# A change to a kernel

A Trainium2 kernel in raw Bass. Each change is traced through the code before it is run; then its result is given, and at the end why.

## The inputs

From the reference program:

~~~python
D_MODEL = 1024
BATCH = 1
SEQ = 256
DEPTH = 2
DH = 64
QBLK = 128
NSA_HEADS = 8
NSA_GROUPS = 2
NSA_R = NSA_HEADS // NSA_GROUPS
L_CMP = 32
D_CMP = 16
CMP_HIDDEN = 128
L_SLC = 64
N_SEL = 8
WINDOW = 512
MLA_HEADS = 4
MLA_NOPE = 64
MLA_ROPE = 32
MLA_V = 64
MLA_Q_LORA = 384
MLA_KV_LORA = 128
ROPE_THETA = 10000.0
FOX_HEADS = 4
XA_HEADS = 4
MEM_LEN = 256
D_FF = 4 * D_MODEL
T5_BUCKETS = 32
T5_MAX_DIST = 128
NSA_W = NSA_HEADS * DH
NSA_KV = NSA_GROUPS * DH
MLA_W = MLA_HEADS * MLA_V
FOX_W = FOX_HEADS * DH
XA_W = XA_HEADS * DH
IN_SIZES = (NSA_W, NSA_KV, NSA_KV, NSA_KV, NSA_KV, NSA_KV, NSA_KV, 3 * NSA_HEADS,
            MLA_Q_LORA, MLA_KV_LORA, MLA_ROPE,
            FOX_W, FOX_W, FOX_W, FOX_HEADS)
N_IN = sum(IN_SIZES)
DN_ALPHA = (2 * DEPTH) ** 0.25
DN_BETA = (8 * DEPTH) ** -0.25
LN_EPS = 1e-5
RMS_EPS = 1e-6
NEG = -1e30
FORCE = 1e4
BRANCH_W = D_MODEL // 2
N_BRANCHES = 3
POOL_WINDOWS = (2, 4, 8, 16)
POOL_GROUPS = 4
RET_HEADS = 4
RET_CHUNK = 128
def setup_inputs(seed=0):
    out = dict(first_inputs(seed))
    for name, value in second_inputs(seed + 1).items():
        if name != "x":
            out[name + "_2"] = value
    return out
def setup_inputs(seed=0):
    import zlib
    import numpy as np
    out = dict(_drawn_inputs(seed))
    spreads = {}
    factors = {'cmp_pe': 6.588,
     'mla_q_norm': 8.0,
     'mla_kv_norm': 8.0,
     'b_ada_2': 4.66,
     'pool_scale_2': 3.999,
     'ret_norm_g_2': 6.827,
     'rwkv_w2_2': 7.319,
     'rwkv_a0_2': 7.826,
     'rwkv_k_k_2': 3.738,
     'rwkv_k_a_2': 3.877,
     'rwkv_ln_w_2': 7.105,
     'rwkv_ln_b_2': 43.423}
    for name, (base, spread) in spreads.items():
        noise = np.random.default_rng([zlib.crc32(name.encode()), seed]).standard_normal(out[name].shape)
        drawn = base * np.exp(spread * noise) if base else spread * noise
        out[name] = __import__('jax').numpy.asarray(drawn.astype(out[name].dtype))
    for name, factor in factors.items():
        out[name] = (out[name] * factor).astype(out[name].dtype)
    return out
~~~

## The kernel

This version passes the check below. Parts that the changes do not touch are left out, as marked.

~~~python
import collections
from contextlib import ExitStack
import numpy as np
import concourse.bass as bass
from concourse import mybir
F32 = mybir.dt.float32
I32 = mybir.dt.int32
F32R = mybir.dt.float32r
ALU = mybir.AluOpType
ACT = mybir.ActivationFunctionType
AX = mybir.AxisListType.X
L = 2
NEG = -1e30
ALPHA = float(4 ** 0.25)
PW = 2048
RAW, SPLIT = 3, 2
EH = float(np.exp(-0.5))
def offsets(items):
    table, at = {}, 0
# ... lines 20 to 62 left out
PLAN = [(l, key, NARROW.get(key, PW)) for part in (FIRST, SECOND) for l in range(L) for key in part.split()]
PIECE = {(l, key): n for n, (l, key, width) in enumerate(PLAN)}
# ... lines 65 to 69 left out
    l, key, width = PLAN[n]
    if key in WINDOWED:
        return key in POOL_LOW
    return key[0] in "hbo" and key != "h0_0" or key == "rw0" or (key, l) == ("rw6", 1)
def ahead(n):
    l, key, width = PLAN[n]
    if key in ("misc", "fq", "fk", "fv", "xq", "xo", "dn3_3") or key[0:2] in ("rw", "rq", "rk", "rv", "rg", "pg", "wg") \
# ... lines 77 to 88 left out
    def now(self):
        return self.sem, self.n
    def mark(self, *name):
        self.table[name if len(name) > 1 else name[0]] = (self.sem, self.n)
# ... lines 93 to 102 left out
    def wait_ge(self, sem, n):
        if self.met.get(id(sem), 0) < n:
            self.met[id(sem)] = n
            self.e.wait_ge(sem, n)
# ... lines 107 to 118 left out
    def take(self, w, *name, keep=False):
        b = self.order.pop(0)
        for sem, n in self.freed.get(self.held[b], {}).values():
            w.wait_ge(sem, n)
        self.held[b] = name
        self.where[name] = b
        if not keep:
            self.order.append(b)
        return self.tiles[b]
    def give(self, *name):
        self.order.append(self.where[name])
    def __getitem__(self, name):
        return self.tiles[self.where.get(name, 0)]
    def free(self, name, at):
        self.freed.setdefault(name, {})[id(at[0])] = at
def v(ap, **k):
    names = list(k)
    return ap.rearrange("p (" + " ".join(names) + ") -> p " + " ".join(names), **{a: b for a, b in k.items() if b})
def f32(a):
    return a.bitcast(F32)
class Mem:
    def __init__(self, nc, ctx):
# ... lines 141 to 144 left out
            return [v(stack.enter_context(nc.sbuf_tensor(name + h, [128, n], F32R))[:, :], **dims) for h in "hl"]
        self.ring = ctx.enter_context(nc.sbuf_tensor("ring", [128, RAW, PW], F32))
        self.parts = [[ctx.enter_context(nc.sbuf_tensor(f"part{i}{h}", [128, PW], F32R))[:, :] for h in "hl"]
                      for i in range(SPLIT)]
        self.X = pair(ctx, "X", k=8, n=256)
        self.cg = cg = sb(ctx, "cg", CGN)
        G = lambda n: cg[:, CGO[n][0]:CGO[n][1]]
        self.ident, self.blk, self.ui, self.negh, self.one, self.valid = (
            G(n) for n in ("ident", "blk", "ui", "negh", "one", "valid"))
        self.hsel = v(G("hsel"), c=4, h=8)
        x = sb(ctx, "x", 2048)
        self.x3 = v(x, t=2, c=1024)
        self.small = sb(ctx, "small", 160)
        self.adac = sb(ctx, "adac", 48)
        self.ci = sb(ctx, "ci", 16)
# ... lines 160 to 164 left out
        self.cst = v(sb(ctx, "cst", 36 * L), l=L, c=36)
        s1 = ExitStack()
        S = lambda n, c: sb(s1, n, c)
        self.hid = hid = S("hid", 6144)
        self.xTr = v(hid[:, 4096:6144], k=8, n=256)
        self.toep = v(hid[:, 2048:4096], h=8, k=256)
# ... lines 171 to 173 left out
        self.bias = v(S("bias", 2048), h=8, k=256)
# ... lines 175 to 180 left out
        self.mg = v(rows, k=8, n=256)
# ... lines 182 to 198 left out
        self.A1 = pair(s1, "A", k=8, n=256)
        self.raws = [S("raw0", 512), S("raw1", 512)]
# ... lines 201 to 208 left out
        self.Pr = [S(f"Pr{i}", 512) for i in range(3)]
# ... lines 210 to 218 left out
        self.xk = v(self.K4.rearrange("p t h d -> p (t h d)")[:, 0:512], c=2, n=256)
        s1.close()
        s2 = ctx.enter_context(ExitStack())
        S = lambda n, c: sb(s2, n, c)
        self.c2 = c2 = S("c2", C2O["dm"][0])
# ... lines 224 to 226 left out
        self.v2b = S("v2b", 1024)
        self.grow = S("grow", 1024)
# ... lines 229 to 258 left out
class Zone:
    def __init__(self, Z):
        z = lambda a, n: Z[:, a * 512:(a + n) * 512]
        self.rq3, self.rv3, self.rk3, self.u3 = (v(z(2 * i, 2), t=2, c=512) for i in range(4))
        self.xs = v(z(10, 4), t=2, c=1024)
        self.turn = [z(14, 1), z(15, 1)]
        self.ee = v(z(10, 2), c=4, n=256)
        self.praw = z(12, 2)[:, 0:514].rearrange("p (c n) -> p c n", c=2)
        self.wa = z(14, 1)[:, 0:256]
        self.n8 = z(15, 1)[0:8, 0:256]
        self.qTr = v(z(8, 2), h=4, n=256)
# ... lines 270 to 281 left out
def attention_units(kind):
    if kind == "n":
        return [(f"n{bi}", i, p) for bi in range(2) for i in range(2) for p in range(4)]
    return [(kind, i, p) for i in range(2) for p in range(2)]
# ... lines 286 to 307 left out
PROJ_T = {"fq": "fq", "fk": "fk", "q0": "nq0", "q1": "nq1", "ks": "kskw"}
PROJ_N = {"misc": "misc", "fv": "fv", "cq0": "cq0", "cq1": "cq1", "vs": "vsvw"}
VECTOR_OUT = ("fq", "fv", "cq1", "q1", "vs")
class Jobs:
    def __init__(self, names, run):
        self.left, self.run, self.over = list(names), run, set()
    def fill(self):
        if self.left:
            name = self.left.pop(0)
            self.run(name)
            self.over.add(name)
    def need(self, *names):
        while not self.over.issuperset(names):
            self.fill()
    def rest(self):
        while self.left:
            self.fill()
class Engines:
    def __init__(self, nc, ctx, A, out):
        sem = lambda n: ctx.enter_context(nc.semaphore(n))
        self.A, self.out = A, out
        self.mem = Mem(nc, ctx)
        self.psum = Psum([ctx.enter_context(nc.psum_tensor(f"ps{i}", [128, 512], F32)) for i in range(8)])
# ... lines 331 to 337 stand in the diff
        self.restart()
    def restart(self):
        self.psum.restart()
        self.tensor = Signal(self.sems["tensor"], self.done)
# ... lines 342 to 344 left out
    def raw(self, n):
# ... lines 346 to 348 left out
def tensor_program(w, K):
    e, M, P, ps, at, done = w.e, K.mem, K.tensor, K.psum, K.at, K.done
    ident, ui, X = M.ident, M.ui, M.X
    def mm(o, a, b, st, sp):
        return e.matmul(o, a, b, start=st, stop=sp)
    def mm3(o, a, b, st, sp):
        mm(o, a[0], b[0], st, False)
        mm(o, a[0], b[1], False, False)
        return mm(o, a[1], b[0], False, sp)
    def turn(o, a):
        return e.transpose(o, a, ident[0:a.shape[0], 0:a.shape[0]])
    def weights(l, key):
        n = PIECE[l, key]
        if key.startswith(PLAIN):
            w.wait_ge(*at["piece", n])
            return K.raw(n)
        w.wait_ge(*at["low", n, 0])
        w.wait_ge(*at["low", n, 1])
        return K.part(n)
    def gemmT(l, name, key, xT, x_at, widths=(128, 128), nk=8, k0=0, ncol=256, col0=0, frees=True):
        n = PIECE[l, key]
        hl = [v(h[:, 0:nk * ncol], k=nk, c=ncol) for h in weights(l, key)]
# ... lines 371 to 381 left out
    def gemmN(l, name, key, xT, x_at, ncol=256):
        n = PIECE[l, key]
        hl = [v(h, k=8, c=ncol) for h in weights(l, key)]
        t = ps.take(w, name, l)
        for i in range(2):
            for k in range(8):
                w.wait_ge(*at[x_at + (k // 2,)])
                last = mm3(t[:, i * 256:i * 256 + ncol], [h[:, k, i * 128:(i + 1) * 128] for h in xT],
# ... lines 390 to 395 stand in the diff
            for step in x_at[c // 4]:
                w.wait_ge(*at[step])
            for m in range(2):
# ... lines 399 to 411 stand in the diff
        tok = slice(i * 128, (i + 1) * 128)
        if kind[0] == "n":
            r = slice(64 * (h // 4), 64 * (h // 4) + 64)
# ... lines 415 to 444 left out
        nt, S = key_tiles(u), M.Sr[slot(l, u)]
# ... lines 446 to 462 left out
    def attention(l, units, fill):
        for t in range(len(units) + 2):
            if t >= 2:
                turn_weights(l, units[t - 2])
            if t < len(units):
                scores(l, units[t])
            fill()
            if t >= 2:
                weigh(l, units[t - 2])
# ... lines 472 to 559 left out
    def mixer(l):
# ... lines 561 to 592 left out
        for c in range(0, 8, 2):
# ... lines 594 to 596 left out
            for m in range(2):
                for i in range(2):
                    a, q, _ = srcs[c + m]
                    last = turn(t[:, (m * 2 + i) * 128:(m * 2 + i + 1) * 128], a[:, i, q * 128:(q + 1) * 128])
            last.then_inc(*P("OT", c // 2, l))
        for bq in (1, 2):
            for j in range(4):
                gemmT(l, ("br", bq, j), f"br{bq + 1}", M.A1, ("OT", l), nk=2, k0=2 + 2 * bq, ncol=1024, col0=256 * j,
                      frees=j == 3)
# ... lines 606 to 620 stand in the diff
        for m in range(2):
# ... lines 622 to 654 stand in the diff
    for l in range(L):
# ... lines 656 to 658 left out
    P.mark("first block")
# ... lines 660 to 703 left out
        for _ in range(4):
# ... lines 705 to 728 left out
        for src, n in ((M.bt, "bN"), (M.kt, "kN")):
# ... lines 730 to 901 left out
    for l in range(L):
# ... lines 903 to 908 left out
        P.mark("end2", l)
        jobs.rest()
        P.mark("PR read", l)
        for j in range(4):
# ... lines 913 to 919 stand in the diff
    X, x3, xh3, small, ui = M.X, M.x3, M.xh3, M.small, M.ui
# ... lines 921 to 923 left out
    def split_to(n):
        while state["split"] <= min(n, len(PLAN) - 1):
            m = state["split"]
            state["split"] += 1
            if m in SPLIT_NO and not low_on_pool(m):
                raw, (hi, lo), c = K.raw(m), K.part(m), PLAN[m][2] // 2
                for h in range(2):
                    w.wait_ge(*at["hi", m, h])
                    e.tensor_tensor(lo[:, h * c:h * c + c], raw[:, h * c:h * c + c], f32(hi[:, h * c:h * c + c]),
                                    ALU.subtract).then_inc(*V("low", m, h))
    def use(l, key):
        split_to(ahead(PIECE[l, key]))
    def bank(*name):
        w.wait_ge(*done[name if len(name) > 1 else name[0]])
        return ps[name]
    def low(raw, hl, *name):
        return e.tensor_tensor(hl[1], raw, f32(hl[0]), ALU.subtract).then_inc(*V(*name))
# ... lines 941 to 962 stand in the diff
        w.wait_ge(*at["rstd", name, l])
        e.scalar_tensor_tensor(out=s[:, 0:1], in0=s[:, 26:27], scalar=-1.0, in1=s[:, 31:32], op0=ALU.mult,
                               op1=ALU.mult).then_inc(*V("shift", name, l))
        for h in range(2):
            c = slice(512 * h, 512 * h + 512)
            if n == 0:
                w.wait_ge(*at["mem", l, 0])
            else:
                w.wait_ge(*done["T", f"ln{n - 1}", l, 3])
                w.wait_ge(*at["x", f"ln{n - 1}", l])
            e.tensor_scalar(xh3[:, 0, c], x3[:, 0, c], s[:, 24:25], s[:, 30:31], ALU.subtract,
                            ALU.mult).then_inc(*V("xh", 0, h, name, l))
    def norm_turned(l, n):
        name = f"ln{n}"
        lo = V1N * l
        g = M.v1[:, lo + V1O["lng"][0] + 8 * n:lo + V1O["lng"][0] + 8 * n + 8]
        b = M.v1[:, lo + V1O["lnb"][0] + 8 * n:lo + V1O["lnb"][0] + 8 * n + 8]
        after("v1")
        turned(("T", name, l), ("X", name, l), g, b, M.raws)
    def turned(src, dst, g, b, raws):
# ... lines 983 to 1002 stand in the diff
        a, b = M.rt[:, 0, 0:nh], M.rt[:, 1, 0:nh]
        w.wait_ge(*V.now())
        e.tensor_tensor(a, s4, rc[:, i, :].unsqueeze(1).unsqueeze(1).to_broadcast([128, nh, 2, 16]), ALU.mult).then_inc(*V())
        e.tensor_tensor(b, s4, rs[:, i, :].unsqueeze(1).unsqueeze(1).to_broadcast([128, nh, 2, 16]), ALU.mult).then_inc(*V())
# ... lines 1007 to 1029 left out
    def soften(l, u):
# ... lines 1031 to 1035 left out
        S, b = M.Sr[slot(l, u)][:, :, 0:nk], v(t[:, :], j=2, k=256)[:, :, 0:nk]
        scale = float(96 ** -0.5) if u[0] == "m" else 0.125
# ... lines 1038 to 1044 left out
        e.tensor_reduce(column(M.nmv, u), S, AX, ALU.max, negate=True).then_inc(*V("max", u, l))
    def close(l, u):
        kind, i, _ = u
# ... lines 1048 to 1069 left out
    def attention(l, units, fill):
        for t in range(len(units) + 2):
            if t >= 2 and t % 3:
                turned_weights(l, units[t - 2])
            if t < len(units):
                soften(l, units[t])
            fill()
            if t >= 2 and closes(units[t - 2]):
                close(l, units[t - 2])
# ... lines 1079 to 1162 left out
                e.tensor_copy(M.bias[:, 2 * i:2 * i + 2, :], bank("bias", i)[:, :]).then_inc(*V("bias", i))
# ... lines 1164 to 1232 left out
        e.tensor_tensor(v(M.xtmp, h=8, d=64), v(t[:, :], h=8, d=64), ri.unsqueeze(2).to_broadcast([128, 8, 64]),
                        ALU.mult).then_inc(*V())
# ... lines 1235 to 1237 left out
    def mixer(l):
# ... lines 1239 to 1277 left out
        for bq in (1, 2, 0):
            for j in range(4):
# ... lines 1280 to 1290 left out
                else:
                    tmp = M.Pr[k % 2]
# ... lines 1293 to 1296 left out
                    e.tensor_tensor(m, m, tmp, ALU.add).then_inc(*V("merged", bq, j, l))
# ... lines 1298 to 1301 left out
        for j in range(4):
            use(l, f"mix{j}")
            if j == 0:
                w.wait_ge(*at["memhi", l])
                low(M.memT, M.A1, "mem", l, 0)
                for q in range(1, 4):
                    V.mark("mem", l, q)
            if (l, j) == (0, 0):
# ... lines 1310 to 1316 stand in the diff
        use(l, "xv")
        t = bank("xv", l)
# ... lines 1319 to 1322 left out
        attention(l, attention_units("x"), lambda: None)
        w.wait_ge(*at["xOThi", l])
# ... lines 1325 to 1333 stand in the diff
        small_, cs, tmp = small, M.cs, M.Pr[0]
        after("pos")
# ... lines 1336 to 1357 left out
        w.wait_ge(*V.now())
        e.tensor_scalar(rr, rr, -1.0, float(np.pi / 2), ALU.mult, ALU.add).then_inc(*V("turned angles"))
# ... lines 1360 to 1369 stand in the diff
        e.tensor_scalar(c[:, 16:24], c[:, 16:24], 0.25, None, ALU.mult).then_inc(*V())
        e.tensor_scalar(c[:, 24:28], second_vectors(l, "w0"), 0.5, None, ALU.mult).then_inc(*V())
        e.tensor_scalar(c[:, 28:32], second_vectors(l, "a0"), 0.5, None, ALU.mult).then_inc(*V())
        e.tensor_scalar(c[:, 32:36], second_vectors(l, "ka"), -1.0, 1.0, ALU.mult, ALU.add).then_inc(*V("cst", l))
    def mlp(l):
        for g in range(4):
            for j in range(4 * g, 4 * g + 4):
                use(l, f"up{j}")
                raw = M.raws[j % 2]
                hv = v(raw, c=2, n=256)
# ... lines 1380 to 1409 stand in the diff
            return
        w.wait_ge(*at["rows", 2, l])
        for i, h in ((1, 0), (1, 1), (0, 1)):
            c = slice(512 * h, 512 * h + 512)
            w.wait_ge(*at["xh", i, h, "ln2", l])
            e.tensor_tensor(x3[:, i, c], xh3[:, i, c], M.rows[:, c], ALU.mult).then_inc(*V())
# ... lines 1416 to 1432 left out
    def rms(first):
        if first:
            q4 = v(small[:, 36:40], i=2, h=2)
            w.wait_ge(*at["squares"])
            e.tensor_tensor(sc2[:, 2:4], q4[:, :, 0], q4[:, :, 1], ALU.add).then_inc(*V())
            w.wait_ge(*V.now())
# ... lines 1439 to 1445 stand in the diff
        w.wait_ge(*V.now())
        return e.scalar_tensor_tensor(out=sc2[:, 2:4], in0=sc2[:, 2:4], scalar=1e-6, in1=mv[:, :, 1], op0=ALU.add, op1=ALU.add)
# ... lines 1448 to 1514 left out
        c_ = M.cst[:, l, :]
# ... lines 1516 to 1728 left out
    for l in range(L):
# ... lines 1730 to 1742 left out
            merge(l, 2, hf)
# ... lines 1744 to 1761 stand in the diff
    for i in range(2):
        e.scalar_tensor_tensor(out=x3[:, i, :], in0=x3[:, i, :], scalar=sc2[:, 4 + i:5 + i], in1=M.fgr, op0=ALU.mult,
                               op1=ALU.mult).then_inc(*V("out", i))
def scalar_program(w, K):
    e, M, S, ps, at, done = w.e, K.mem, K.scalar, K.psum, K.at, K.done
    X, x3, xh3, small = M.X, M.x3, M.xh3, M.small
    state = {"split": 0}
    def act(o, a, f, **k):
        return e.activation(o, a, f, **k)
    def copy(o, a):
        return e.activation(o, a, ACT.Copy)
    def split_to(n):
        while state["split"] <= min(n, len(PLAN) - 1):
            m = state["split"]
            state["split"] += 1
            if m in SPLIT_NO:
                raw, hi, c = K.raw(m), K.part(m)[0], PLAN[m][2] // 2
# ... lines 1779 to 1785 left out
    def bank(*name):
        w.wait_ge(*done[name if len(name) > 1 else name[0]])
        return ps[name]
# ... lines 1789 to 1791 left out
    def layernorm(l, n):
# ... lines 1793 to 1796 left out
        else:
            w.wait_ge(*done["T", f"ln{n - 1}", l, 3])
            w.wait_ge(*at["x", f"ln{n - 1}", l])
        for h in range(2):
            c = slice(512 * h, 512 * h + 512)
# ... lines 1802 to 1818 stand in the diff
        b = M.v1[:, lo + V1O["lnb"][0] + 8 * n:lo + V1O["lnb"][0] + 8 * n + 8]
        w.wait_ge(*at["v1"])
        turned(("T", f"ln{n}", l), ("X", f"ln{n}", l), g, b, M.raws)
    def turned_weights(l, u):
        t = bank("pT", u, l)
        old = three_before(l, u)
        if old:
            w.wait_ge(*done["pv", old[0], old[1]])
        c = 2 * key_tiles(u) * 128
        copy(M.Pr[slot(l, u)][:, 0:c], t[:, 0:c]).then_inc(*S("pT", u, l))
# ... lines 1829 to 1839 left out
    def attention(l, units, fill):
        for t in range(len(units) + 2):
            if t >= 2 and t % 3 == 0:
                turned_weights(l, units[t - 2])
            if t < len(units):
                exponentials(l, units[t])
            fill()
# ... lines 1847 to 1849 left out
        act(az, az, ACT.Exp, scale=-1.0).then_inc(*S())
        w.wait_ge(*at["cg"])
        w.wait_ge(*S.now())
        act(az, az, ACT.Ln, bias=M.one).then_inc(*S("softplus", l))
# ... lines 1854 to 1954 left out
    def cross(l):
# ... lines 1956 to 1963 left out
        copy(M.A1[0][:, 0:2, :], v(bank("xOT", l)[:, :], c=2, n=256)).then_inc(*S("xOThi", l))
# ... lines 1965 to 1967 left out
    def mlp(l):
        for g in range(4):
            for j in range(4 * g, 4 * g + 4):
                use(l, f"up{j}")
# ... lines 1972 to 1978 stand in the diff
                copy(M.A1[0][:, 2 * (j % 4):2 * (j % 4) + 2, :], hv).then_inc(*S("hhi", j, l))
            for j in range(4):
                use(l, f"dn{j}_{g}")
                if (l, g, j) == (0, 1, 0):
                    w.wait_ge(*at["angles"])
                    act(M.cs[:, 1], v(M.Pr[0][:, 0:128], t=2, d=64), ACT.Sin).then_inc(*S())
                    w.wait_ge(*at["turned angles"])
                    act(M.cs[:, 0], v(M.Pr[0][:, 128:256], t=2, d=64), ACT.Sin).then_inc(*S("cs"))
# ... lines 1987 to 2034 left out
    def prepare(l, jobs):
# ... lines 2036 to 2043 left out
        c_ = M.cst[:, l, :]
# ... lines 2045 to 2084 left out
        act(ee, M.cu, ACT.Exp, scale=-1.0).then_inc(*S("e-", l))
# ... lines 2086 to 2090 left out
        for n, dst in (("bN", M.bN), ("kN", M.kN)):
# ... lines 2092 to 2131 left out
def gpsimd_program(w, K):
    e, M, G, ps, at, done, A, here = w.e, K.mem, K.gpsimd, K.psum, K.at, K.done, K.A, K.here
    x3, xh3, small, sc2 = M.x3, M.xh3, M.small, M.sc2
# ... lines 2135 to 2152 left out
    def job1(l, name):
        key = PROJ_T.get(name) or PROJ_N.get(name) or {"h0": "w1k", "h1": "w1v", "up": "uq"}.get(name, name)
        if (l, key) in PIECE:
# ... lines 2156 to 2169 left out
    def mixer(l):
# ... lines 2171 to 2176 left out
        if l == 0:
# ... lines 2178 to 2181 left out
            src = bass.AP(tensor=row.tensor, offset=row.offset, ap=[[1, 128], [512, 8], [1, 256]])
            e.dma_start(M.toep, src).then_inc(*here["toep"]("toep"))
        for _ in range(6):
            jobs.fill()
        w.wait_ge(*at["cvar", l])
        root(small[:, 36:40], small[:, 36:40], 4).then_inc(*G("crstd", l))
        jobs.rest()
        for b in (2, 3, 0, 1):
            use(l, f"br{b}")
        w.wait_ge(*at["merged", l])
# ... lines 2192 to 2211 stand in the diff
        mixer(l)
        layernorm(l, 0)
        use(l, "xk")
        use(l, "xv")
        norm_rows(l, 0)
        use(l, "xq")
# ... lines 2218 to 2226 stand in the diff
    w.wait_ge(*at["rows", 2, L - 1])
    w.wait_ge(*at["xh", 0, 0, "ln2", L - 1])
    e.tensor_tensor(x3[:, 0, 0:512], xh3[:, 0, 0:512], M.rows[:, 0:512], ALU.mult).then_inc(*G())
    w.wait_ge(*G.now())
    e.tensor_tensor(x3[:, 0, 0:512], x3[:, 0, 0:512], M.rows[:, 1024:1536], ALU.add).then_inc(*G("x", 0, 0, "fast"))
# ... lines 2232 to 2240 left out
        for src, n in ((Z.rq3, "rq"), (Z.rk3, "rk")):
# ... lines 2242 to 2266 left out
    for l in range(L):
# ... lines 2268 to 2279 left out
        for _ in range(5):
            jobs.fill()
        w.wait_ge(*at["bt a", l])
        c_, ka = M.cst[:, l, 32:36], V2N * l + V2O["ka"][0]
# ... lines 2284 to 2323 left out
def sync_program(w, K):
    e, M, at, done, A, here = w.e, K.mem, K.at, K.done, K.A, K.here
    state = {"piece": 0}
    def load_to(n):
        while state["piece"] <= min(n, len(PLAN) - 1):
            m = state["piece"]
            state["piece"] += 1
            if m >= RAW:
                if m - RAW in SPLIT_NO:
                    w.wait_ge(*at["low", m - RAW, 1])
                else:
                    w.wait_ge(*done["piece", m - RAW])
            l, key, width = PLAN[m]
            e.dma_start(K.raw(m), A["w"][PK[l, key], :, 0:width]).then_inc(*here[f"piece{m % RAW}"]("piece", m))
    def load(name, dst, src, *step):
        e.dma_start(dst, src).then_inc(*here[name](*(step or (name,))))
# ... lines 2340 to 2350 left out
    for l in range(L):
        load_to(PIECE[l, "fv"] + 2)
        if l == 0:
            load("x", M.x3, A["x"])
# ... lines 2355 to 2367 stand in the diff
        for n in ("ar a", "e-", "kd", "bt a"):
            w.wait_ge(*at[n, l])
        load("late", M.late, A["c2"][:, C2O["dm"][0]:C2N], "late", l)
    load_to(PIECE[L - 1, "out2"])
    w.wait_ge(*done["end2", L - 1])
# ... lines 2373 to 2380 left out
def build(nc, A, out):
    with ExitStack() as ctx:
        K = Engines(nc, ctx, A, out)
        for program in (tensor_program, vector_program, scalar_program, gpsimd_program, sync_program):
            program(Port(Count()), K)
        K.at, K.done = ({k: a for k, a in t.items() if a[0] is not None} for t in (K.at, K.done))
# ... lines 2387 to 2389 left out
        def _(e):
            tensor_program(Port(e), K)
        @block.vector
        def _(e):
            vector_program(Port(e), K)
        @block.scalar
        def _(e):
            scalar_program(Port(e), K)
        @block.gpsimd
        def _(e):
            gpsimd_program(Port(e), K)
        @block.sync
        def _(e):
            sync_program(Port(e), K)
def constants():
    f = np.float32
    P = 128
    p = np.arange(P)
    cg = np.zeros((P, CGN), f)
    def put(arr, table, name, val):
        arr[:, table[name][0]:table[name][1]] = np.asarray(val, f).reshape(val.shape[0], -1) if hasattr(val, "shape") else val
# ... lines 2411 to 2447 left out
    c2 = np.zeros((P, C2N), f)
# ... lines 2449 to 2469 left out
        M = ((j[:, None] <= i[None, :]) & (j[:, None] > i[None, :] - w)) / np.minimum(i + 1, w)[None, :] \
# ... lines 2471 to 2477 left out
def host_layout(I):
    cg, c1, c2, oh = constants()
# ... lines 2480 to 2484 left out
    def put(l, key, m):
        a = kc(m)
        W[PK[(l, key)], :, 0:a.shape[1]] = a
# ... lines 2488 to 2492 left out
    v2b = np.zeros((L, 128, 1024), f)
    cat = lambda *a: np.concatenate(a, axis=1)
    for l in range(L):
# ... lines 2496 to 2500 left out
        for key, c in (("cmpk", wi[:, nkc]), ("cmpv", wi[:, nvc])):
# ... lines 2502 to 2508 left out
        put(l, "w1k", I["cmp_w1"][l, 0]); put(l, "w1v", I["cmp_w1"][l, 1])
        for b in range(3):
            for j in range(4):
                put(l, f"g{b}_{j}", I["w_gate"][l][:, b * 1024 + j * 256:b * 1024 + (j + 1) * 256])
# ... lines 2513 to 2527 stand in the diff
        for n, key in enumerate(("u", "pg", "rq", "rk", "rv", "rg")):
            for j in range(2):
                put(l, f"{key}{j}", w2[:, r[n] + j * 256:r[n] + (j + 1) * 256])
# ... lines 2531 to 2556 left out
        for n, key in (("w0", "rwkv_w0_2"), ("a0", "rwkv_a0_2"), ("kk", "rwkv_k_k_2"), ("ka", "rwkv_k_a_2"),
                       ("lnw", "rwkv_ln_w_2"), ("lnb", "rwkv_ln_b_2")):
# ... lines 2559 to 2569 left out
def kernel(**inputs):
# ... lines 2571 to 2575 left out
    A = {}
    for k, a in arrays.items():
        A[k] = nc.dram_tensor(f"in_{k}", a.shape, _mybir.dt.from_np(a.dtype), kind="ExternalInput").ap()
# ... lines 2579 to 2583 left out
~~~

## The check

Each version is built for the chip and then run in the instruction-level simulator with its race detector on. The run must end, and the outputs must be finite and agree with the reference within bounds. A version can fail by a data race, a semaphore race, a deadlock, NaN or inf, wrong values, a read of memory that it has not written, or a refusal by the build. The simulator fills memory that was never written with NaN and refuses most reads of bytes that still belong to an earlier tile. The race detector takes semaphore waits and drains, with what follows from them, as order. Queue order serves between TensorE's matmuls and transposes, except in the row-tile case below; on another engine it does not order a compute instruction's write after an earlier compute instruction's read, whatever the distance. It also counts as data races, when nothing orders them, two engines on one PSUM bank and 32-partition quadrant, reads included; two matmuls from different row tiles of one tiling mode into one bank and quadrant; and two Pool instructions in which different Q7 cores both read or both write the same 16 partitions, the cores being counted from each operand's start partition. A wait on an engine's compute instruction covers its earlier compute instructions. Most reads of SBUF or PSUM bytes last written under another tensor's name are refused, padding included.

## Change 1, to the kernel above

~~~diff
--- before.py
+++ after.py
@@ -331,7 +331,7 @@
         self.scr = nc.dram_tensor("scr", (8, 512), F32, kind="Internal").ap()
         self.sems = {n: sem(n + "_done") for n in ("tensor", "vector", "scalar", "gpsimd")}
         arrivals = ["xT0", "xT1", "cg", "c", "v2", "pos", "freq", "c1", "v1", "oh", "x", "memT", "late", "fg", "rows",
-                    "c2", "v2b", "scr", "toep", "out0", "out1", "ada0", "ada1"] + [f"piece{i}" for i in range(RAW)]
+                    "c2", "v2b", "scr", "toep", "out0", "out1", "ada0", "ada1", "ada2"] + [f"piece{i}" for i in range(RAW)]
         self.sems |= {n: sem(n + "_here") for n in arrivals}
         self.at = collections.defaultdict(lambda: (None, 0))
         self.done = collections.defaultdict(lambda: (None, 0))
@@ -390,6 +390,34 @@
                            [h[:, k, :] for h in hl], k == 0, k == 7)
         last.then_inc(*P(name, l))
         P.mark("piece", n)
+    def wide(l, name, key, j, xT, x_at, first=True, last=True):
+        ch, kh = j // 2, j % 2
+        hl = [v(h, k=4, c=512) for h in weights(l, key)]
+        for i in range(2):
+            t = ps.take(w, name, i, ch, l, keep=True) if first and kh == 0 else ps[name, i, ch, l]
+            for k in range(4):
+                w.wait_ge(*at[x_at + ((4 * kh + k) // 2,)])
+                m = mm3(t[:, :], [h[:, 4 * kh + k, i * 128:(i + 1) * 128] for h in xT], [h[:, k, :] for h in hl],
+                        first and kh == 0 and k == 0, last and kh == 1 and k == 3)
+            if last and kh == 1:
+                m.then_inc(*P(name, i, ch, l))
+                ps.give(name, i, ch, l)
+        if not (last and kh == 1):
+            m.then_inc(*P())
+        P.mark("piece", PIECE[l, key])
+    def ada(l, j):
+        if j == 0:
+            ps.take(w, "ada", l, keep=True)
+            w.wait_ge(*at["c act"])
+        t, o = ps["ada", l], 2048 * (j % 3)
+        w.wait_ge(*at["ada", l, j])
+        for m in range(2):
+            for k in range(8):
+                c = o + 256 * k + 128 * m
+                last = mm(t[:, 2 * j + m:2 * j + m + 1], M.hid[:, c:c + 128], M.ci[:, k:k + 1], k == 0, k == 7)
+        last.then_inc(*P("ada", l, j))
+        if j == 11:
+            ps.give("ada", l)
     def turn_x(src, name, *x_at):
         for c in range(0, 8, 2):
             t = ps.take(w, *name, c // 2)
@@ -399,13 +427,6 @@
                 for i in range(2):
                     last = turn(t[:, (m * 2 + i) * 128:(m * 2 + i + 1) * 128], src[:, i, (c + m) * 128:(c + m + 1) * 128])
             last.then_inc(*P(*name, c // 2))
-    def ada_column(l, j):
-        t = ps.take(w, "ada", l, j)
-        w.wait_ge(*at["ada sum", l, j])
-        o = 4096 + 256 * (j % 6)
-        for m in range(2):
-            last = mm(t[:, m:m + 1], M.hid[:, o + 128 * m:o + 128 * m + 128], M.one, True, True)
-        last.then_inc(*P("ada", l, j))
     def queries(l, u, j):
         kind, i, p = u
         h = pair_heads(u)[j]
@@ -606,15 +627,17 @@
         for j in range(4):
             gemmT(l, ("br", 0, j), f"br{j // 2}", M.A1, ("OT", l), nk=4, ncol=512, col0=256 * (j % 2), frees=j % 2 == 1)
         for j in range(4):
-            gemmN(l, ("mix", j), f"mix{j}", X, ("mg", l))
+            wide(l, "mix", f"mix{j}", j, X, ("mg", l))
     def cross(l):
         gemmT(l, "xk", "xk", M.A1, ("mem", l))
         gemmN(l, "xv", "xv", M.A1, ("mem", l))
         turn_x(M.xh3, ("T", "ln0", l), *[[("xh", 0, h, "ln0", l), ("xh", 1, h, "ln0", l)] for h in range(2)])
+        ada(l, 0)
+        ada(l, 1)
         gemmT(l, "xq", "xq", X, ("X", "ln0", l))
         for n in ("xk", "xv", "xq"):
             w.wait_ge(*at[n, l])
-        attention(l, attention_units("x"), lambda: None)
+        attention(l, attention_units("x"), Jobs(range(2, 8), lambda j: ada(l, j)).fill)
         t = ps.take(w, "xOT", l)
         for i in range(2):
             w.wait_ge(*at["o", "x", i, l])
@@ -622,33 +645,27 @@
             for i in range(2):
                 last = turn(t[:, (m * 2 + i) * 128:(m * 2 + i + 1) * 128], M.accm[:, i, m * 128:(m + 1) * 128])
         last.then_inc(*P("xOT", l))
+        ada(l, 8)
         hl = [v(h, k=2, c=1024) for h in weights(l, "xo")]
         w.wait_ge(*at["xOT", l])
-        for j in range(4):
-            t = ps.take(w, "xo", j, l)
-            for i in range(2):
+        for i in range(2):
+            for ch in range(2):
+                t = ps.take(w, "xo", i, ch, l)
                 for k in range(2):
-                    last = mm3(t[:, i * 256:(i + 1) * 256], [h[:, k, i * 128:(i + 1) * 128] for h in M.A1],
-                               [h[:, k, j * 256:(j + 1) * 256] for h in hl], k == 0, k == 1)
-            last.then_inc(*P("xo", j, l))
+                    last = mm3(t[:, :], [h[:, k, i * 128:(i + 1) * 128] for h in M.A1],
+                               [h[:, k, ch * 512:(ch + 1) * 512] for h in hl], k == 0, k == 1)
+                last.then_inc(*P("xo", i, ch, l))
         P.mark("piece", PIECE[l, "xo"])
+        ada(l, 9)
     def mlp(l):
         turn_x(M.xh3, ("T", "ln1", l), *[[("xh", 0, h, "ln1", l), ("xh", 1, h, "ln1", l)] for h in range(2)])
+        ada(l, 10)
+        ada(l, 11)
         for g in range(4):
             for j in range(4 * g, 4 * g + 4):
                 gemmT(l, ("up", j), f"up{j}", X, ("X", "ln1", l))
             for j in range(4):
-                hl = [v(h, k=8, c=256) for h in weights(l, f"dn{j}_{g}")]
-                tt = [ps.take(w, "dn", j, g, i, l) for i in range(2)]
-                for k in range(8):
-                    w.wait_ge(*at["h", 4 * g + k // 2, l])
-                    for i in range(2):
-                        last = mm3(tt[i][:, 0:256], [h[:, k, i * 128:(i + 1) * 128] for h in M.A1], [h[:, k, :] for h in hl],
-                                   k == 0, k == 7)
-                last.then_inc(*P("dn", j, g, l))
-                P.mark("piece", PIECE[l, f"dn{j}_{g}"])
-                if 3 <= 4 * g + j < 15:
-                    ada_column(l, 4 * g + j - 3)
+                wide(l, "dn", f"dn{j}_{g}", j, M.A1, ("h", l, g), first=g == 0, last=g == 3)
         if l < L - 1:
             turn_x(M.xh3, ("T", "ln2", l), *[[("xh", 0, h, "ln2", l), ("xh", 1, h, "ln2", l)] for h in range(2)])
     w.wait_ge(*at["cg"])
@@ -913,7 +930,7 @@
             gemmT(l, ("bw", 2, j), f"bw2_{j // 2}", M.A2[l], ("A2", l), nk=4, ncol=512, col0=256 * (j % 2), frees=j % 2 == 1)
         P.mark("A2 read", l)
         for j in range(4):
-            gemmN(l, ("out", j), f"out{j}", X, ("mg2", l))
+            wide(l, "out", f"out{j}", j, X, ("mg2", l))
     P.mark("end")
 def vector_program(w, K):
     e, M, V, ps, at, done = w.e, K.mem, K.vector, K.psum, K.at, K.done
@@ -941,22 +958,20 @@
     def copy_out(l, name, dst, src):
         e.tensor_copy(dst, src).then_inc(*V(name, l))
         ps.free((name, l), V.now())
-    def residual(l, name, j, t, scale, *gone):
-        o = x3[:, :, j * 256:(j + 1) * 256]
-        e.scalar_tensor_tensor(out=o, in0=o, scalar=scale, in1=v(t[:, :], t=2, c=256), op0=ALU.mult,
-                               op1=ALU.add).then_inc(*V())
-        ps.free(name, V.now())
-        for i in range(2):
-            w.wait_ge(*V.now())
-            stats(i, j)
-    def stats(i, j):
-        q = 64 + 24 * i + 6 * j
-        e.bn_stats(small[:, q:q + 6], x3[:, i, j * 256:(j + 1) * 256]).then_inc(*V())
+    def residual(l, name, i, ch):
+        o, t = x3[:, i, ch * 512:(ch + 1) * 512], bank(name, i, ch, l)
+        e.scalar_tensor_tensor(out=o, in0=o, scalar=ALPHA, in1=t[:, :], op0=ALU.mult, op1=ALU.add).then_inc(*V())
+        ps.free((name, i, ch, l), V.now())
+        w.wait_ge(*V.now())
+        stats(i, ch)
+    def stats(i, ch):
+        q = 64 + 24 * i + 6 * ch
+        e.bn_stats(small[:, q:q + 6], x3[:, i, ch * 512:(ch + 1) * 512]).then_inc(*V())
     def layernorm(l, n):
         s, name = small, f"ln{n}"
         w.wait_ge(*V.now())
         for i in range(2):
-            e.bn_aggr(s[:, 24 + 2 * i:26 + 2 * i], s[:, 64 + 24 * i:88 + 24 * i]).then_inc(*V())
+            e.bn_aggr(s[:, 24 + 2 * i:26 + 2 * i], s[:, 64 + 24 * i:76 + 24 * i]).then_inc(*V())
         w.wait_ge(*V.now())
         mv = v(s[:, 24:28], i=2, a=2)
         e.tensor_scalar(s[:, 28:30], mv[:, :, 1], 1e-5, None, ALU.add).then_inc(*V("var", name, l))
@@ -983,20 +998,16 @@
         for c in range(0, 8, 2):
             raw = v(raws[(c // 2) % 2], c=2, n=256)
             hl = [h[:, c:c + 2, :] for h in X]
-            if c % 4 == 0:
-                t = bank(*src, c // 2)
-                for m in range(2):
-                    e.tensor_scalar(raw[:, m, :], t[:, m * 256:(m + 1) * 256], g[:, c + m:c + m + 1],
-                                    b[:, c + m:c + m + 1], ALU.mult, ALU.add).then_inc(*V())
-                ps.free((*src, c // 2), V.now())
-                w.wait_ge(*V.now())
-                e.tensor_copy(hl[0], raw).then_inc(*V())
-                w.wait_ge(*V.now())
-            else:
-                w.wait_ge(*at[("Xhi",) + dst + (c // 2,)])
+            t = bank(*src, c // 2)
+            if c >= 4:
+                w.wait_ge(*at[dst + (c // 2 - 2,)])
+            for m in range(2):
+                e.tensor_scalar(raw[:, m, :], t[:, m * 256:(m + 1) * 256], g[:, c + m:c + m + 1],
+                                b[:, c + m:c + m + 1], ALU.mult, ALU.add).then_inc(*V())
+            ps.free((*src, c // 2), V.now())
+            w.wait_ge(*at[("Xhi",) + dst + (c // 2,)])
+            w.wait_ge(*V.now())
             low(raw, hl, *dst, c // 2)
-            if c % 4 == 0:
-                w.wait_ge(*V.now())
     def rope(l, dst, src, i, nh, *name):
         rc, rs = (v(M.c1[:, C1O[n][0]:C1O[n][1]], t=2, d=16) for n in ("rcos", "rsin"))
         s4 = src.rearrange("p h (s d) -> p h s d", s=2)
@@ -1310,7 +1321,9 @@
                 w.wait_ge(*at["x"])
             if l and j == 0:
                 w.wait_ge(*at["x", "ln2", l - 1])
-            residual(l, (("mix", j), l), j, bank(("mix", j), l), ALPHA)
+            if j % 2:
+                for i in range(2):
+                    residual(l, "mix", i, j // 2)
     def cross(l):
         layernorm(l, 0)
         use(l, "xk")
@@ -1325,9 +1338,9 @@
         low(v(ps["xOT", l][:, :], c=2, n=256), [h[:, 0:2, :] for h in M.A1], "xOT", l)
         ps.free(("xOT", l), V.now())
         use(l, "xo")
-        for j in range(4):
-            t = bank("xo", j, l)
-            residual(l, ("xo", j, l), j, t, ALPHA)
+        for i in range(2):
+            for ch in range(2):
+                residual(l, "xo", i, ch)
         layernorm(l, 1)
         norm_turned(l, 1)
     def angles():
@@ -1360,10 +1373,11 @@
     def second_vectors(l, n):
         return M.v2[:, V2N * l + V2O[n][0]:V2N * l + V2O[n][1]]
     def small_constants(l):
-        am, c = M.adac[:, 24 * l:24 * l + 24], M.cst[:, l, :]
+        c = M.cst[:, l, :]
         after("v2")
-        w.wait_ge(*V.now())
-        e.tensor_tensor(c[:, 0:24], am, second_vectors(l, "bada"), ALU.add).then_inc(*V())
+        w.wait_ge(*done["ada", l, 11])
+        e.tensor_tensor(c[:, 0:24], ps["ada", l][:, 0:24], second_vectors(l, "bada"), ALU.add).then_inc(*V())
+        ps.free(("ada", l), V.now())
         w.wait_ge(*V.now())
         e.scalar_tensor_tensor(out=c[:, 8:16], in0=c[:, 8:16], scalar=1.0, in1=second_vectors(l, "ng"), op0=ALU.add,
                                op1=ALU.mult).then_inc(*V())
@@ -1380,30 +1394,17 @@
                 w.wait_ge(*at["relu", j, l])
                 e.tensor_tensor(hv, hv, hv, ALU.mult).then_inc(*V("square", j, l))
                 w.wait_ge(*at["hhi", j, l])
-                low(hv, [h[:, 2 * (j % 4):2 * (j % 4) + 2, :] for h in M.A1], "h", j, l)
+                low(hv, [h[:, 2 * (j % 4):2 * (j % 4) + 2, :] for h in M.A1], "h", l, g, j % 4)
             for j in range(4):
                 use(l, f"dn{j}_{g}")
-                w.wait_ge(*done["dn", j, g, l])
-                if g == 0:
-                    w.wait_ge(*at["x", "ln1", l])
-                for i in range(2):
-                    o = x3[:, i, j * 256:(j + 1) * 256]
-                    e.scalar_tensor_tensor(out=o, in0=o, scalar=ALPHA if g == 0 else 1.0, in1=ps["dn", j, g, i, l][:, 0:256],
-                                           op0=ALU.mult, op1=ALU.add).then_inc(*V("dn", j, g, i, l))
-                    ps.free(("dn", j, g, i, l), V.now())
-                if g == 3:
-                    w.wait_ge(*V.now())
-                    for i in range(2):
-                        stats(i, j)
+                if (g, j) == (0, 0):
+                    small_constants(l)
                 if (l, g, j) == (0, 1, 0):
                     angles()
-                if 3 <= 4 * g + j < 15:
-                    q = 4 * g + j - 3
-                    t = bank("ada", l, q)
-                    e.tensor_copy(M.adac[:, 24 * l + 2 * q:24 * l + 2 * q + 2], t[:, 0:2]).then_inc(*V())
-                    ps.free(("ada", l, q), V.now())
-                if (g, j) == (3, 2):
-                    small_constants(l)
+                if g == 3 and j % 2:
+                    w.wait_ge(*at["x", "ln1", l])
+                    for i in range(2):
+                        residual(l, "dn", i, j // 2)
         layernorm(l, 2)
         if l < L - 1:
             norm_turned(l, 2)
@@ -1439,7 +1440,7 @@
             return e.tensor_scalar(sc2[:, 2:4], sc2[:, 2:4], 1e-6, None, ALU.add)
         w.wait_ge(*V.now())
         for i in range(2):
-            e.bn_aggr(small[:, 24 + 2 * i:26 + 2 * i], small[:, 64 + 24 * i:88 + 24 * i]).then_inc(*V())
+            e.bn_aggr(small[:, 24 + 2 * i:26 + 2 * i], small[:, 64 + 24 * i:76 + 24 * i]).then_inc(*V())
         mv = v(small[:, 24:28], i=2, a=2)
         w.wait_ge(*V.now())
         e.tensor_tensor(sc2[:, 2:4], mv[:, :, 0], mv[:, :, 0], ALU.mult).then_inc(*V())
@@ -1744,18 +1745,20 @@
         otmp = [t.rearrange("p c n -> p (c n)") for t in (M.bt, M.kt)]
         for j in range(4):
             use(l, f"out{j}")
-            t = bank(("out", j), l)
-            tmp = v(otmp[j // 2][:, 512 * (j % 2):512 * (j % 2) + 512], t=2, c=256)
-            w.wait_ge(*at["grow", l])
-            e.tensor_tensor(tmp, v(t[:, :], t=2, c=256), M.grow[:, j * 256:(j + 1) * 256].unsqueeze(1).to_broadcast([128, 2, 256]),
-                            ALU.mult).then_inc(*V())
-            ps.free((("out", j), l), V.now())
-            o = x3[:, :, j * 256:(j + 1) * 256]
-            w.wait_ge(*V.now())
-            e.tensor_tensor(o, o, tmp, ALU.add).then_inc(*V())
-            w.wait_ge(*V.now())
+            if j % 2 == 0:
+                continue
+            ch = j // 2
             for i in range(2):
-                stats(i, j)
+                t = bank("out", i, ch, l)
+                tmp = otmp[ch][:, 512 * i:512 * i + 512]
+                w.wait_ge(*at["grow", l])
+                e.tensor_tensor(tmp, t[:, :], M.grow[:, ch * 512:(ch + 1) * 512], ALU.mult).then_inc(*V())
+                ps.free(("out", i, ch, l), V.now())
+                o = x3[:, i, ch * 512:(ch + 1) * 512]
+                w.wait_ge(*V.now())
+                e.tensor_tensor(o, o, tmp, ALU.add).then_inc(*V())
+                w.wait_ge(*V.now())
+                stats(i, ch)
     rms(False).then_inc(*V("rvar", L))
     w.wait_ge(*at["rrstd", L])
     w.wait_ge(*at["fg"])
@@ -1802,17 +1805,12 @@
             act(xh3[:, 1, c], x3[:, 1, c], ACT.Identity, scale=small[:, 31:32], bias=small[:, 0:1]).then_inc(
                 *S("xh", 1, h, name, l))
     def turned(src, dst, g, b, raws):
-        for c in (2, 6):
+        for c in range(0, 8, 2):
             t = bank(*src, c // 2)
-            raw = v(raws[1], c=2, n=256)
-            if c == 6:
-                w.wait_ge(*at[dst + (1,)])
             for m in range(2):
-                act(raw[:, m, :], t[:, m * 256:(m + 1) * 256], ACT.Identity, scale=g[:, c + m:c + m + 1],
-                    bias=b[:, c + m:c + m + 1]).then_inc(*S())
+                act(X[0][:, c + m, :], t[:, m * 256:(m + 1) * 256], ACT.Identity, scale=g[:, c + m:c + m + 1],
+                    bias=b[:, c + m:c + m + 1]).then_inc(*S(*(("Xhi",) + dst + (c // 2,))))
             ps.free((*src, c // 2), S.now())
-            w.wait_ge(*S.now())
-            copy(X[0][:, c:c + 2, :], raw).then_inc(*S(*(("Xhi",) + dst + (c // 2,))))
     def norm_turned(l, n):
         lo = V1N * l
         g = M.v1[:, lo + V1O["lng"][0] + 8 * n:lo + V1O["lng"][0] + 8 * n + 8]
@@ -1972,7 +1970,7 @@
                 t = bank(("up", j), l)
                 hv = v(M.raws[j % 2], c=2, n=256)
                 if j >= 2:
-                    w.wait_ge(*at["h", j - 2, l])
+                    w.wait_ge(*at["h", l, (j - 2) // 4, (j - 2) % 4])
                 act(hv, v(t[:, :], c=2, n=256), ACT.Relu).then_inc(*S("relu", j, l))
                 ps.free((("up", j), l), S.now())
                 w.wait_ge(*at["square", j, l])
@@ -2192,20 +2190,6 @@
         load_rows(l, 0)
         for j in range(4):
             use(l, f"mix{j}")
-    def ada_sum(l, j):
-        wt = v(M.hid[:, 2048 * (j % 2):2048 * (j % 2) + 2048], k=8, c=256)
-        o = 4096 + 256 * (j % 6)
-        w.wait_ge(*at["ada", l, j])
-        w.wait_ge(*at["c act"])
-        e.tensor_tensor(wt, wt, M.ci[:, 0:8].unsqueeze(2).to_broadcast([128, 8, 256]), ALU.mult).then_inc(*G())
-        w.wait_ge(*G.now())
-        e.tensor_tensor(wt[:, 0:4, :], wt[:, 0:4, :], wt[:, 4:8, :], ALU.add).then_inc(*G())
-        w.wait_ge(*G.now())
-        e.tensor_tensor(wt[:, 0:2, :], wt[:, 0:2, :], wt[:, 2:4, :], ALU.add).then_inc(*G())
-        if j >= 6:
-            w.wait_ge(*done["ada", l, j - 6])
-        w.wait_ge(*G.now())
-        e.tensor_tensor(M.hid[:, o:o + 256], wt[:, 0, :], wt[:, 1, :], ALU.add).then_inc(*G("ada sum", l, j))
     e.dma_start(M.v1, A["v1"]).then_inc(*here["v1"]("v1"))
     w.wait_ge(*at["cg"])
     for l in range(L):
@@ -2218,9 +2202,6 @@
         use(l, "xo")
         layernorm(l, 1)
         norm_rows(l, 1)
-        for g in range(3):
-            for j in range(4):
-                ada_sum(l, 4 * g + j)
         layernorm(l, 2)
         if l < L - 1:
             norm_rows(l, 2)
@@ -2355,13 +2336,13 @@
         load_to(PIECE[l, "br1"])
         w.wait_ge(*done["OT", 3, l])
         load("memT", M.memT, A["memT"], "memT", l)
+        load_to(PIECE[l, "mix3"])
+        w.wait_ge(*at["merged", l])
         for j in range(12):
-            load_to(PIECE[l, f"dn{j % 4}_{j // 4}"] + 4)
-            if j < 2:
-                w.wait_ge(*at["merged", l])
-            else:
-                w.wait_ge(*at["ada sum", l, j - 2])
-            load(f"ada{j % 2}", v(M.hid[:, 2048 * (j % 2):2048 * (j % 2) + 2048], k=8, c=256),
+            load_to(PIECE[l, "xk"] + (j if j < 4 else 3 + max(0, j // 2 - 3)))
+            if j > 2:
+                w.wait_ge(*done["ada", l, j - 3])
+            load("ada" + str(j % 3), v(M.hid[:, 2048 * (j % 3):2048 * (j % 3) + 2048], k=8, c=256),
                  v(A["w"][PK[l, f"ada{j}"]], k=8, c=256), "ada", l, j)
     for l in range(L):
         load_to(PIECE[l, "rv1"] + 3)
@@ -2513,15 +2494,17 @@
         put(l, "br0", I["w_br_nsa"][l][:, 0:512]); put(l, "br1", I["w_br_nsa"][l][:, 512:])
         put(l, "br2", I["w_br_mla"][l]); put(l, "br3", I["w_br_fox"][l])
         for j in range(4):
-            put(l, f"mix{j}", I["w_mix_out"][l][:, j * 256:(j + 1) * 256])
-            put(l, f"out{j}", I["w_out_2"][l][:, j * 256:(j + 1) * 256])
+            r_, c_ = slice(512 * (j % 2), 512 * (j % 2) + 512), slice(512 * (j // 2), 512 * (j // 2) + 512)
+            put(l, f"mix{j}", I["w_mix_out"][l][r_, c_])
+            put(l, f"out{j}", I["w_out_2"][l][r_, c_])
         put(l, "xq", I["xa_w_q"][l]); put(l, "xk", I["xa_w_kv"][l][:, 0:256]); put(l, "xv", I["xa_w_kv"][l][:, 256:])
         put(l, "xo", I["xa_w_o"][l])
         for j in range(16):
             put(l, f"up{j}", I["mlp_w_up"][l][:, j * 256:(j + 1) * 256])
         for j in range(4):
             for g in range(4):
-                put(l, f"dn{j}_{g}", I["mlp_w_down"][l][g * 1024:(g + 1) * 1024, j * 256:(j + 1) * 256])
+                at = g * 1024 + 512 * (j % 2)
+                put(l, f"dn{j}_{g}", I["mlp_w_down"][l][at:at + 512, 512 * (j // 2):512 * (j // 2) + 512])
         for j in range(12):
             put(l, f"ada{j}", I["w_ada_2"][l][:, j * 256:(j + 1) * 256])
         w2 = I["w_in_2"][l]
~~~

### Trace

**Step 1. The hunks in order.**
- Engines: semaphore "ada2" is added.
- Tensor program: `wide` is new, with four kept banks per name and K split in halves. `ada` is new, with one kept bank. `ada_column` goes. mix, out and dn use `wide`. xo now runs as (i, ch) with 512 columns. Ada jobs 2–7 fill the cross attention.
- Vector program:
  - `residual` and `stats` work per (i, ch), and `bn_aggr` reads 12 columns per i.
  - `turned` is rewritten.
  - `small_constants` reads the ada bank and moves to (g, j) = (0, 0).
  - `mlp` drops the per-g dn adds, and steps "h" are renamed.
  - The output stage is rewritten.
- Scalar program: `turned` now covers all four banks and writes X[0] directly. The wait on "h" is renamed.
- Gpsimd program: `ada_sum` goes.
- Sync program: ada loads go through three slots of M.hid.
- Host: mix, out and dn are laid out as 512x512 blocks.

**Step 2. Semaphore and ada slots.** `at["ada", l, j]` lies on the semaphore "ada" + j % 3. Load 3 waits `done["ada", l, 0]`, and that matmul waited for load 0, so two loads never share a semaphore in flight. Slots are 0:2048, 2048:4096 and 4096:6144 of hid, which has 6144 columns, so they fit. The first three loads wait "merged". The printed lines show no reader of hid after that point except ada. Lines of the mixer that touch hid are left out, so only this much can be said.

**Step 3. Does the load order lock up?** For j = 0, 1, 2 the pieces xk, xv, xq are requested without any ada wait. For j = 3, xo is requested (which needs xk consumed), then `done["ada", l, 0]` is awaited. The tensor program runs xk, xv, the turns, ada 0, ada 1 and then xq, and all of these are loaded by then. Attention makes 4 + 2 = 6 fills for jobs 2..7. Ada 8 follows the xOT turns and ada 9 follows xo. Load 9 needs ada 6, which lies inside attention, and the pieces up0 and up1 needed at j = 8 and 10 wait only on xv and xq. No cycle appears.

**Step 4. `wide` in PSUM.** For mix, j = 0 takes (i=0, ch=0) and (i=1, ch=0). j = 1 continues in them with kh = 1, raises `P(name, i, ch, l)` and gives them back. j = 2 and 3 do the same for ch = 1. Start is set only at kh = 0, k = 0, once per bank. By the Trainium skill's PSUM page a start clears the bits of its own bank, so other banks keep accumulating. For dn, four banks stay held from g = 0 to g = 3, leaving four for up. A shape check: t[:, :] is 512 fp32, one bank, and the moving operand is 512 wide. The host block has four k-tiles of 512 columns, 2048 in all, matching `v(h, k=4, c=512)`. Row offset 512 * (j % 2) matches kh and column block j // 2 matches ch.

**Step 5. The ada bank.** Each column is a closed group of eight matmuls. A later start clears bits, not data, so finished columns survive. After ada 11 the bank goes to the end of the rotation. up0–up3 take four banks, dn j=0 two, and dn j=2 two, the last of which is the ada bank. Its take waits for the vector's free in `small_constants` at (0, 0), which does not depend on dn j=2. No deadlock follows.

**Step 6. Is A1 overwritten while dn still reads it?** The removed vector wait `done["dn", j, g, l]` used to protect it. The scalar engine now writes A1[0] for j = 4 after `bank(("up", 4), l)`. That matmul follows dn3_0 on TensorE, where the skill says matmuls complete in program order. The vector's low write comes after "relu" and "hhi". The removed wait is therefore replaced.

**Step 7. Names of h.** `low(..., "h", l, g, j % 4)` is matched by `x_at + ((4 * kh + k) // 2,)`: kh = 0 gives 0, 0, 1, 1 and kh = 1 gives 2, 2, 3, 3. The scalar wait at j = 5 is `("h", l, 0, 3)`, correct for j - 2 = 3.

**Step 8. Statistics.** ch = 0 fills 64:70 (plus 24i) and ch = 1 fills 70:76, and `64 + 24 * i:76 + 24 * i` reads exactly both. The residual waits for itself before `stats`.

**Step 9. `turned`, SBUF side.** The vector writes raw at c = 0 into raws[0], at c = 2 into raws[1], and at c = 4 and 6 after `at[dst + (c // 2 - 2,)]`, which are the lows that read them. Scalar accesses to raws[1] from earlier phases precede its "xh" steps, on which the turns wait. X[0] is written by scalar after the turns, so TensorE's earlier reads of X are complete. The vector waits Xhi before subtracting. SBUF is in order.

**Step 10. `turned`, PSUM side.** Which engines read each turn bank, and what separates them? The vector has:
`t = bank(*src, c // 2)` then `e.tensor_scalar(raw[:, m, :], t[:, m * 256:(m + 1) * 256], ...)`.
The scalar has, for the same c:
`t = bank(*src, c // 2)` then `act(X[0][:, c + m, :], t[:, m * 256:(m + 1) * 256], ...)`.
In the version before, c % 4 == 0 belonged to the vector and c = 2, 6 to scalar, so no turn bank had two readers. Now all four banks have two.

At c = 0 in ln0, both engines are released by the same value, `done["T", "ln0", l, 0]`. The vector's wait on `at[("Xhi",) + dst + (c // 2,)]` stands after its two `tensor_scalar` reads, so it cannot order them after the activation. The scalar waits for nothing of the vector in the loop. At c = 4 the vector waits only for its own low of bank 0, which implies the activation on bank 0, not that on bank 2. At c = 6 the gap is the same.

Both reads span all 128 partitions, hence every quadrant of the bank. The PSUM page of the Trainium skill counts ScalarE-read against VectorE-read in one bank and quadrant as a collision, and the check counts it as a data race. The contrast is xOT, where `w.wait_ge(*at["xOThi", l])` precedes the vector's read of the bank scalar has copied.

**Step 11. Remaining places.** In the output stage `otmp[ch][:, 512 * i:...]` uses four disjoint blocks, and each bank is read by the vector alone. The xo residuals and the dn residuals are read by the vector alone. `small_constants` has one PSUM input and one SBUF input, which is legal. Its reader of the ada bank waits `done["ada", l, 11]`, the last write. The new activation output is float32r in X[0], as the earlier copy was.

**Step 12. Weighing.** Slots, loads, accumulation flags, names and host blocks hold together, and values would come out right if bank reads did not clash. The one fault is the unordered pair of reads of every turn bank by VectorE and ScalarE. It is independent of schedule, since no wait separates them, and it is first met at layer 0, ln0, c = 0. The forecast is that the race detector reports a PSUM bank conflict there.

Verdict before the run: it fails with a data race (chance of passing: 5 in 100).

### Result

The version failed with a data race.

~~~text
PsumBankConflict: PSUM bank conflict (core 0): Activation READ(ps6) and the earlier DVE READ(ps6) both use PSUM bank 6, partitions 0-31, and nothing orders them: the earlier instruction is DVE instruction #237 and engine Activation is only synchronized with DVE instructions through #233.
Prior Instruction I-13211 : DVE TensorScalarPtr out=[dt.float32@raw0_set+256:[[512, 128], [1, 256]]] in=[dt.float32@ps6_set+256:[[512, 128], [1, 256]], dt.float32@v1_set+41:[[432, 128], [1, 1]], dt.float32@v1_set+65:[[432, 128], [1, 1]]] op0=AluOpType.mult reverse0=False op1=AluOpType.add reverse1=False apply_transpose=False is_tensor_scalar_addr=False is_scalar_tensor_tensor=False is_tensor_tensor_scan=False negate_second_output=False  update:S[vector_done]++1
Current Instruction I-16011 : ACT Activation wait:S[tensor_done]>=148 out=[dt.float32r@Xh_set:[[2048, 128], [1, 256]]] in=[dt.float32@ps6_set:[[512, 128], [1, 256]], dt.float32@v1_set+64:[[432, 128], [1, 1]], dt.float32@v1_set+40:[[432, 128], [1, 1]], 0] func=ActivationFunctionType.Identity  update:S[scalar_done]++1
~~~

## Trying a fix

Step 10 found it. In bank 6 the vector's `tensor_scalar`, DVE instruction #237, is unordered with the `Xh` activation, which is synchronized only through #233. The "Xhi" wait must precede the vector's reads; it already exists there, and one move covers all four banks and every caller.

~~~diff
--- before.py
+++ after.py
@@ -1002,9 +1002,9 @@
             if c >= 4:
                 w.wait_ge(*at[dst + (c // 2 - 2,)])
+            w.wait_ge(*at[("Xhi",) + dst + (c // 2,)])
             for m in range(2):
                 e.tensor_scalar(raw[:, m, :], t[:, m * 256:(m + 1) * 256], g[:, c + m:c + m + 1],
                                 b[:, c + m:c + m + 1], ALU.mult, ALU.add).then_inc(*V())
             ps.free((*src, c // 2), V.now())
-            w.wait_ge(*at[("Xhi",) + dst + (c // 2,)])
             w.wait_ge(*V.now())
             low(raw, hl, *dst, c // 2)
~~~

The "Xhi" step ends at the second activation of its bank, so the wait orders both scalar reads before both vector reads. The scalar's `turned` loop waits for nothing of the vector, so no cycle arises. Both engines still free the bank, and `take` waits for both. No count or space changes. The remaining risk is a second fault in left-out lines, such as an earlier user of the `raws` of the second block or of M.hid; it weighs moderately. Chance of passing: 79 in 100.

The patched version passed the check.

The run confirms that the moved wait orders the two readers of each turn bank; the patched version was not run on a chip. It cures the fault by placing one existing wait earlier. What it gives up is the overlap of the vector's affine reads with the scalar's for the same bank. Giving each bank one reader again, as before the change, is another place to mend; the kernel before the change passed with that split, but no run shown tested it together with the rest of the change.

## Why change 1 failed

The rule comes from the PSUM page of the Trainium skill and from the check: two engines on one bank and 32-partition quadrant need an order between them, two reads included, even where their columns differ. Before the change, `if c % 4 == 0:` in the vector program and `for c in (2, 6):` in the scalar program gave every turn bank one reader.

A chip would be harmed when the reads overlap: that page reports an error and wrong data for such pairs.

The trace in hindsight. Step 10 decided it: it set the two `bank(*src, c // 2)` reads side by side and found the Xhi wait after the vector's reads. The message prints no norm name, so "layer 0, ln0" is only likely. Step 3 rests on the order of the pieces after xk, which is left out, and step 2 says that mixer lines on hid are left out. The passing run of the patched version settles the doubts about the ada slots, the load order, the kept banks, the "h" names and the statistics as far as the check goes, since the patch alters none of those lines.

To carry over. When work on a PSUM bank is split anew between ScalarE and VectorE, list every access to each bank and 32-partition quadrant, reads included, and find the wait that puts the second engine's access after the first's. A wait placed after the second access does not count. The same holds for TensorE's writes against either engine, while accesses to different quadrants need no such order.
